# A change to a kernel

A Trainium2 kernel in raw Bass. Each change is traced through the code before it is run; then its result is given, and at the end why.

## The inputs

From the reference program:

~~~python
D_MODEL = 1024
BATCH = 1
SEQ = 256
DEPTH = 2
HEAD_DIM = 64
BLOCK = 128
LRU_WIDTH = D_MODEL // 2
LRU_BLOCKS = 8
LRU_BLOCK = LRU_WIDTH // LRU_BLOCKS
CONV_WIDTH = 4
LRU_C = 8.0
FOX_HEADS = (D_MODEL // 2) // HEAD_DIM
DIL_HEADS = (D_MODEL // 2) // HEAD_DIM
DIL_PATTERN = ((128, 1), (512, 4), (2048, 16))
SWA_Q_HEADS = (D_MODEL // 2) // HEAD_DIM
SWA_KV_HEADS = 2
SWA_WINDOW = 128
MEM_LEN = 256
XA_HEADS = 4
XA_HEAD_DIM = D_MODEL // XA_HEADS
D_FF = 4 * D_MODEL
ROPE_THETA = 10000.0
EPS = 1e-6
N_EVEN = (DEPTH + 1) // 2
N_ODD = DEPTH // 2
FOX_W = FOX_HEADS * HEAD_DIM
DIL_W = DIL_HEADS * HEAD_DIM
SWA_QW = SWA_Q_HEADS * HEAD_DIM
SWA_KW = SWA_KV_HEADS * HEAD_DIM
AB_IN = 2 * LRU_WIDTH + 3 * FOX_W + FOX_HEADS
AB_MIX = LRU_WIDTH + FOX_W
CD_IN = 3 * DIL_W + SWA_QW + 2 * SWA_KW
CD_MIX = DIL_W + SWA_QW
DEPTH_2 = 1
GRID_W = 64
N_Q_HEADS = 8
N_KV_HEADS = 2
ATTN_WIDTH = N_Q_HEADS * HEAD_DIM
KV_WIDTH = N_KV_HEADS * HEAD_DIM
Q_BLOCK = 128
DN_HEADS = 8
def setup_inputs(seed=0):
    out = dict(first_inputs(seed))
    for name, value in second_inputs(seed + 1).items():
        if name != "x":
            out[name + "_2"] = value
    return out
def setup_inputs(seed=0):
    import zlib
    import numpy as np
    out = dict(_drawn_inputs(seed))
    spreads = {}
    factors = {'lru_b_a': 8.0,
     'lru_b_i': 3.425,
     'cd_sink': 8.0,
     'xa_norm': 3.073,
     'b_ada_2': 5.005,
     'norm1_w_2': 3.358,
     'q_norm_w_2': 8.0,
     'k_norm_w_2': 8.0,
     'dn_norm_w_2': 7.719,
     'norm2_w_2': 3.332}
    for name, (base, spread) in spreads.items():
        noise = np.random.default_rng([zlib.crc32(name.encode()), seed]).standard_normal(out[name].shape)
        drawn = base * np.exp(spread * noise) if base else spread * noise
        out[name] = __import__('jax').numpy.asarray(drawn.astype(out[name].dtype))
    for name, factor in factors.items():
        out[name] = (out[name] * factor).astype(out[name].dtype)
    return out
~~~

## The kernel

This version passes the check below. Parts that the changes do not touch are left out, as marked.

~~~python
import math
from contextlib import ExitStack
import numpy as np
import concourse.bass as bass
from concourse import mybir
F32 = mybir.dt.float32
ALU = mybir.AluOpType
ACT = mybir.ActivationFunctionType
AX = mybir.AxisListType
P = 128
S = 256
D = 1024
DC = D // P
TT = S // P
# ... lines 15 to 17 left out
NE = 16
CAP = 2 * S // NE
EG = P // CAP
NG = NE // EG
# ... lines 22 to 26 left out
COLS = {}
# ... lines 28 to 36 left out
CONS = {}
NCON = 0
for _name, _n in (("ones", P), ("eps", 1), ("ident", P), ("rot2", P),
# ... lines 40 to 44 left out
def constants():
    c = np.zeros((P, NCON), np.float32)
    def put(name, a):
        at, n = CONS[name]
        a = np.asarray(a, np.float32).reshape(a.shape[0], -1)
        c[:a.shape[0], at:at + n] = a
    i = np.arange(P)
    put("ident", np.eye(P))
    put("ones", np.ones((P, P)))
# ... lines 54 to 87 left out
    put("slot", np.broadcast_to(np.arange(CAP), (P, CAP)))
# ... lines 89 to 133 left out
def program(nc, a, out, plan):
    ctx = ExitStack()
    with ctx:
        def sb(name, n):
            return ctx.enter_context(nc.sbuf_tensor(name, [P, n], F32))
        def sem(name):
            return ctx.enter_context(nc.semaphore(name))
        ring = sb("ring", SLOTS * UNIT)
        xTt, hTt, side = sb("xT", DC * S), sb("hT", DC * S), sb("side", 2080)
        cols, cons, small_w = sb("cols", NCOL), sb("cons", NCON), sb("small_w", 64 + 256 + 128)
        arena, lru_w_, rtp = sb("arena", 13104), sb("lru_w", 1024), sb("root_pairs", 1024)
        more, rt, rs, sml = sb("more", 1280), sb("root", S), sb("rstd", S), sb("sml", 760)
        pb = ctx.enter_context(nc.psum_tensor("pb", [P, 8, 512], F32))
        def view(t, at, *shape):
            v = t[:, at:at + math.prod(shape)]
# ... lines 149 to 153 left out
        def col(name, i=0, n=1):
            at = COLS[name][0] + i
            return cols[:, at:at + n]
        def con(name, *shape):
            return view(cons, CONS[name][0], *(shape or (CONS[name][1],)))
        ident, ones, eps = con("ident"), con("ones"), con("eps")
# ... lines 160 to 162 left out
        w_f, w_ba, w_rt = view(small_w, 0, DC, 8), view(small_w, 64, DC, 32), view(small_w, 320, DC, NE)
        xT, hT, memT = view(xTt, 0, DC, S), view(hTt, 0, DC, S), view(side, 0, DC, S)
# ... lines 165 to 202 left out
        rw = [more[0:NE, S * i:S * (i + 1)] for i in range(4)]
# ... lines 204 to 213 left out
        nmx, den, es, mxr = small(2, 2), small(2, 2), small(2, 2), small(2, 2)
        csil, modc, g1s, g2s, wq8, hgt1 = small(8), small(48), small(8), small(8), small(1), small(8)
        beta, gl, gct, ekd = small(2, NE), small(2, NE), small(2, NE), small(2, NE)
        sp_a = [small(2, NE) for _ in range(4)]
        alog = small(NE)
        betaF, betaS = small(2, 4, 2), small(2, 4, 2)
        aff, selc, raff = small(2, NE), small(2, NE), small(2)
        top8, warm, eps2, gg, spare = small(8), small(1), small(1), small(8), small(4)
# ... lines 222 to 237 left out
        def slot_ap(u):
# ... lines 239 to 241 left out
            t, at = slot_at(slot_of[u])
            if u >= NDENSE:
                return [t[:, at + i * UNIT // 2:at + (i + 1) * UNIT // 2] for i in range(2)]
            return t[:, at:at + (nr // P) * ncol].rearrange("p (c n) -> p c n", n=ncol)
        ESLOT = [ASLOT, TSLOT, SLOTS, R1, SLOTS + 1, LSLOT, R0, GSLOT, SPLIT]
        for e in range(NE):
            for j in range(NU):
                units.append((a["w_experts"][NU * e + j], D, 512))
                slot_of.append(ESLOT[(NU * e + j) % len(ESLOT)])
        nth = [slot_of[:u + 1].count(slot_of[u]) for u in range(len(units))]
        sga, sgd = view(ring, GSLOT * UNIT, DC, S), view(ring, GSLOT * UNIT + DC * S, DC, S)
        loaded = [sem(f"slot_loaded{i}") for i in range(SLOTS + 3)]
        filled = [sem(f"bank_filled{i}") for i in range(8)]
        freed = [sem(f"bank_freed{i}") for i in range(8)]
        small_w_in, filler_ready = sem("small_weights_loaded"), sem("filler_rows")
# ... lines 257 to 262 stand in the diff
        sum_ready, raw_ready = sem("squares_summed"), sem("raw_rows")
        mn_ready = sem("mem_normed")
        pads, uc_ready, gin_ready, gth_ready = sem("pads_zeroed"), sem("u_convolved"), sem("gelu_inner"), sem("gelu_tanh")
        hb_ready, ly_ready, la_ready = sem("half_biases"), sem("lru_exponent"), sem("lru_decay")
        lw_ready, lx_ready, lru_out = sem("lru_ratio"), sem("lru_root"), sem("lru_out")
        sp_abs, sp_exp, f_ready = sem("softplus_abs"), sem("softplus_exp"), sem("forget_cumulated")
        rot_ready = sem("rotated")
        mx_ready, p_ready, pn_ready, pt_ready = sem("row_max"), sem("probs_raw"), sem("probs_scaled"), sem("probs_turned")
        hid_ready = sem("mlp_squared")
        c_tanh, c_ready, ada_ready = sem("c_tanh"), sem("c_silu"), sem("modulation_rows_summed")
        cin_ready, cv_ready, cvt_ready, cvs_ready = sem("conv_in"), sem("convolved"), sem("conv_tanh"), sem("conv_silu")
        l2_sq, l2_ready = sem("head_squares"), sem("head_normed")
        ba_th, g_ready, gc_ready, gx_ready = sem("beta_tanh"), sem("log_decay"), sem("cumulated"), sem("decay_rate")
        dd_ready, dec_ready, er_ready = sem("decay_diff"), sem("decay_exp"), sem("decay_row_exp")
        kg_ready, kd_ready, ekd_ready, ekx_ready = sem("decayed_kq"), sem("decayed_k_rows"), sem("tile_decay"), sem("tile_exp")
        dn_ready, dzt_ready = sem("delta_gated"), sem("dz_tanh")
        mg_ready = sem("merged")
        rt_mx, rt_e, aff_ready = sem("router_max"), sem("router_exp"), sem("affinity")
        sel_ready, P_ready, PG_ready = sem("selection"), sem("one_hot"), sem("one_hot_gated")
        eth_ready, eg_ready, hg_ready = sem("expert_tanh"), sem("expert_gate"), sem("expert_hidden")
        fin_out = sem("result_chunks")
        dve_step, act_step = sem("dve_step"), sem("act_step")
        blocks_out, blocks_in, inv_out = sem("blocks_stored"), sem("blocks_loaded"), sem("inverses_stored")
        tc_in, tt_in, t64_in = sem("small_inverses_loaded"), sem("diagonals_loaded"), sem("wide_inverses_loaded")
        one_ready, tt_zero, t64_zero, solved = sem("identity"), sem("diagonals_zeroed"), sem("wide_zeroed"), sem("solved")
        inv_ready, s_zero = sem("head_roots_inverted"), sem("states_zeroed")
# ... lines 289 to 308 left out
        def wide_sum(k):
            return wsum[2][:, k, :] if k < 3 else rs[:, :]
        NORMS = ("ab", "mem", "xa0", "mlp0", "cd", "xa1", "mlp1", "final", "n1", "n2")
        SUMMED = ("mem", "xa0", "mlp0", "cd", "xa1", "mlp1", "final")
        FOLDED = ("mlp0", "cd", "mlp1")
        def raw(k):
            return (lru_w_, rtp)[k // 4][:, S * (k % 4):S * (k % 4) + S]
# ... lines 316 to 321 left out
        def copied(eng, *names):
            for name in names:
                b, _, use = fillings[name]
                eng.wait_ge(freed[b], use)
# ... lines 326 to 335 left out
        def _(pe):
            at, bank, hs = [0], [0], [0]
            def fill(name, b=None):
                if b is None:
                    b = bank[0]
                    bank[0] = (b + 1) % 4
                if taken[b]:
                    pe.wait_ge(freed[b], taken[b])
                taken[b] += 1
                fillings[name] = (b, None, taken[b])
                return pb[:, b, :]
            def mark(ins, name, complete=True, u=None):
                b, _, use = fillings[name]
                marks[b] += 1
                ins.then_inc(filled[b], 1)
                if complete:
                    fillings[name] = (b, marks[b], use)
                if u is not None:
                    unit_read[u] = (b, marks[b])
            def take():
                while at[0] in ada_units:
                    at[0] += 1
                u = at[0]
                at[0] += 1
                pe.wait_ge(loaded[slot_of[u]], landed(u))
                return slot_ap(u), u
            def mm(o, l, r, st, sp):
                return nc.tensor.matmul(o, l, r, start=st, stop=sp)
# ... lines 364 to 367 left out
            def columns(tag, rhs, kc=DC, ready=None, middle=None, banks=(None, None), order=None):
                w, u = take()
                nt = w.shape[2] // P
                for b in range(0, nt, 2):
                    ps = fill(f"{tag}{b // 2}", banks[b // 2])
                    for j in range(2):
                        for i, k in enumerate(order or range(kc)):
                            if ready is not None and b == 0 and j == 0:
                                ready(i)
# ... lines 377 to 381 left out
            def raw_columns(tag, norm_tag):
                base = 8 * FOLDED.index(norm_tag)
                columns(tag, raw, ready=lambda i: pe.wait_ge(raw_ready, base + i + 1), middle=norm_tag,
                        order=FINISHED if norm_tag == "cd" else None)
            def norm_of_sum(tag, squares_=sq, b=None):
                ps = fill(f"norm_{tag}", b)
                pe.wait_ge(sum_ready, SUMMED.index(tag) + 1)
                mark(mm(ps[:, 0:S], ones, squares_[:, 0, :], True, True), f"norm_{tag}")
            def rows(tag, lhs, w, u, c0, n):
                for t in range(TT):
# ... lines 392 to 395 left out
                    mark(last, f"{tag}{t}", u=u if t == TT - 1 else None)
            def twice(tag, w):
                for g in range(2):
                    ps = fill(f"{tag}{g}")
                    for k in range(DC):
                        last = mm(ps[:, 0:S], w[:, k, g * P:(g + 1) * P], hT[:, k, :], k == 0, k == DC - 1)
                    mark(last, f"{tag}{g}")
            def norm(tag, sq=sq):
                ps = fill(f"norm_{tag}")
                for c in range(DC):
                    pe.wait_ge(norm_sq, 8 * NORMS.index(tag) + c + 1)
                    last = mm(ps[:, 0:S], ones, sq[:, c, :], c == 0, c == DC - 1)
                mark(last, f"norm_{tag}")
            gate_unit = [None, None]
            def gates(n, part, parts, b=None):
# ... lines 411 to 415 left out
                for m in range(2 * DC * part // parts, 2 * DC * (part + 1) // parts):
                    j, k = divmod(m, DC)
                    c = 2 * (n % 2) + j
                    last = mm(ps[:, j * S:(j + 1) * S], w[:, k, c * P:(c + 1) * P], hT[:, k, :], k == 0, k == DC - 1)
# ... lines 420 to 455 left out
            def paired(items, ready, between):
                def scores(item):
                    stage, p = item
                    if p == 0:
                        ready[stage]()
                    ps = [fill(f"s{first(item) + e}", 4 + e) for e in range(2)]
                    last = [None, None]
                    for qb in range(2):
# ... lines 464 to 468 left out
                        if stage == "fox":
                            for e in range(2):
                                at_ = HD * e + 2 * p + e
                                pick = ident[half(e), at_:at_ + 1].broadcast_to([HD, P])
# ... lines 473 to 509 left out
            def attention(stage, ready, between=None):
# ... lines 511 to 618 left out
            ready = chunk_wait(h_ready)
# ... lines 620 to 647 left out
            def cross(layer):
                columns(f"xk{layer}_0_", raw, ready=lambda k: pe.wait_ge(mn_ready, 9 * layer + k + 1), banks=(5, 6))
# ... lines 650 to 677 left out
                ready = chunk_wait(h_ready)
# ... lines 679 to 696 left out
            def mlp(layer):
                raw_columns(f"up{layer}_0_", f"mlp{layer}")
                ready = chunk_wait(h_ready)
# ... lines 700 to 704 left out
                for i in range(8):
# ... lines 706 to 735 left out
                    if i in (5, 7):
                        for f in (2, 3, 0, 1):
                            ps = fill(f"dn{layer}_{i // 4 - (i == 5)}_{f}", f)
                            for t in range(TT):
# ... lines 740 to 744 left out
            ready = chunk_wait(h_ready)
            def turned(*rs):
                for r in rs:
# ... lines 748 to 752 left out
            columns("cd_kc", hT, ready=ready)
            turned(0, 1)
            w, u = take()
            rows("cd_vc", hT, w, u, 0, 512)
            turned(2, 3)
            columns("cd_qd", hT)
# ... lines 759 to 761 left out
            rows("cd_vd", hT, w, u, 2 * P, P)
# ... lines 763 to 777 left out
            mm(sums[0][:, 0:S], ones, sq[:, 0, :], True, False)
            mm(sums[1][:, 0:S], ones, raw(0), True, False)
            mm(sums[1][:, 0:S], epsm, sq[:, 0, :], False, False)
            pe.wait_ge(norm_sq, 8 * NORMS.index("final") + 16)
            mm(sums[1][:, 0:S], ones, raw(FINISHED[7]), False, False)
            mark(mm(sums[1][:, 0:S], epsm, sq[:, FINISHED[7], :], False, True), "norm_n1")
            mark(mm(sums[0][:, 0:S], ones, sq[:, FINISHED[7], :], False, True), "norm_final")
            ready = chunk_wait(h_ready)
            ps = fill("ba")
            for t in range(TT):
                for k in range(DC):
                    if t == 0:
                        ready(k)
                    last = mm(ps[:, 32 * t:32 * t + 32], hT[:, k, t * P:(t + 1) * P], w_ba[:, k, :], k == 0, k == DC - 1)
            mark(last, "ba")
            columns("dk", hT)
            columns("dq", hT)
            columns("aq", hT)
            pe.wait_ge(g_ready, 1)
            ps = fill("gc")
            for t in range(TT):
                for d in range(2):
                    mm(ps[:, 16 * t + 8 * d:16 * t + 8 * d + 8], cum[:, d, :], gl[:, t, 8 * d:8 * d + 8], True, True)
                last = mm(ps[:, 32 + 16 * t:48 + 16 * t], ones, gl[:, t, :], True, True)
# ... lines 802 to 808 left out
            def head_spread(tag, order, inverse, count, b=None):
                pe.wait_ge(inv_ready, count)
                for r in order:
                    ps = fill(f"{tag}{r}", None if b is None else b + r)
                    for j in range(2):
                        c = 2 * (2 * r + j)
                        for i in range(2):
                            last = mm(ps[half(i), j * S:(j + 1) * S], ident[0:16, c + i:c + i + 1].broadcast_to([16, HD]),
# ... lines 817 to 822 left out
            head_spread("l2", (2, 3, 0, 1), rs[0:16, :], 1)
            rows("av", hT, w, u, 2 * P, P)
            def triangle(h):
                r, c = half(h), h // 2
                ps = fill(f"kk{h}", 4 + 2 * (h % 2))
                for t in range(TT):
# ... lines 829 to 833 left out
                for d in range(2):
                    for t in range(TT):
                        j = 2 * d + t
                        last = mm(ps[:, j * P:(j + 1) * P],
                                  gl[:, t, 8 * d + h:8 * d + h + 1].broadcast_to([P, P]), cum[:, d, :], True, True)
                mark(last, f"gr{h}")
            copied(pe, *(f"l2{r}" for r in range(4)))
            for i, tag in enumerate(("dv", "dz")):
                w, u = take()
                for c in range(4):
# ... lines 844 to 847 left out
                    for k in range(DC):
                        last = mm(ps[:, j * S:(j + 1) * S], w[:, k, c * P:(c + 1) * P], hT[:, k, :], k == 0, k == DC - 1)
# ... lines 850 to 865 left out
            for i in range(2):
                for t in range(TT):
# ... lines 868 to 872 left out
            def one(b, rows_, at, n, l, r):
                return mm(pb[rows_, b, at:at + n], l, r, True, True)
# ... lines 875 to 929 left out
            copied(pe, *(f"tok{i}{t}" for i in range(2) for t in range(TT)))
# ... lines 931 to 958 left out
            for b in range(2):
                ps = [fill(f"do{e}{b}", (0, 6)[e] + b) for e in range(2)]
                for c in (2 * b, 2 * b + 1):
                    for t in range(TT):
# ... lines 963 to 974 left out
            for b in range(4):
                ps = fill(f"au{b}")
                for j in range(2):
                    for k in range(4):
                        last = mm(ps[:, j * S:(j + 1) * S], w[:, k, (2 * b + j) * P:(2 * b + j + 1) * P], gaT[:, k, :], k == 0, k == 3)
                mark(last, f"au{b}", u=u if b == 3 else None)
                if b == 0:
# ... lines 982 to 987 stand in the diff
                ps = fill(f"du{b}")
                for j in range(2):
                    for k in range(4):
                        last = mm(ps[:, j * S:(j + 1) * S], w[:, k, (2 * b + j) * P:(2 * b + j + 1) * P], dnT[:, k, :], k == 0, k == 3)
                mark(last, f"du{b}", u=u if b == 3 else None)
            columns("wo0_", sga, ready=lambda k: pe.wait_ge(mg_ready, k // 2 + 1))
            columns("wo1_", sga)
            norm("n2")
# ... lines 996 to 1006 stand in the diff
                    for c in range(4):
                        last = nc.tensor.transpose(ps[:, c * P:(c + 1) * P], hT[:, 4 * i + c, t * P:(t + 1) * P], ident)
                    mark(last, f"h2_{t}{i}")
            pe.wait_ge(aff_ready, 1)
            ps = fill("affT")
            for t in range(TT):
                last = nc.tensor.transpose(ps[0:NE, t * P:(t + 1) * P], aff[:, t, :], ident)
# ... lines 1014 to 1019 left out
            for t in range(TT):
                last = nc.tensor.transpose(ps[:, 16 * t:16 * t + 16], rw[2][:, t * P:(t + 1) * P], ident[0:NE, 0:NE])
# ... lines 1022 to 1024 left out
            def gather(g, i, b=None):
                ps = fill(f"xe{g}{i}", b)
                for c in range(4):
                    for t in range(TT):
# ... lines 1029 to 1035 left out
            for e in range(NE):
                gate_up(e)
                turn_gates(e)
                if e % EG < 2 and e < NE - EG:
# ... lines 1040 to 1043 left out
        def full(eng, name):
            b, m, _ = fillings[name]
            eng.wait_ge(filled[b], m)
            return pb[:, b, :], freed[b]
# ... lines 1048 to 1052 left out
        def _(sp):
# ... lines 1054 to 1077 left out
            sp.dma_start(xT, a["xT"].rearrange("(c p) t -> p c t", p=P)).then_inc(x_in, 16)
            sp.wait_ge(x_in, 16)
            for u in range(len(units)):
# ... lines 1081 to 1093 left out
                if u == NDENSE + ESLOT.index(SPLIT):
                    full(sp, "norm_n2")
# ... lines 1096 to 1104 left out
                t, at = slot_at(slot_of[u])
                n = nr // P * ncol
                sp.dma_start(t[:, at:at + n], w[:, 0:n]).then_inc(loaded[slot_of[u]], 16)
# ... lines 1108 to 1111 left out
            for c in range(4):
                sp.wait_ge(fin_out, c + 1)
                sp.dma_start(out.rearrange("(c p) t -> p c t", p=P)[:, 2 * c:2 * c + 2, :],
                             xT[:, 2 * c:2 * c + 2, :]).then_inc(out_sent, 16)
            sp.wait_ge(out_sent, 64)
        @block.gpsimd
        def _(pool):
# ... lines 1119 to 1122 left out
            for c in range(DC):
                nc.gpsimd.tensor_scalar(raw(c), memT[:, c, :], col("mem_norm1", c), None, ALU.mult).then_inc(mn_ready, 1)
# ... lines 1125 to 1151 left out
            for d in range(2):
                ins = nc.gpsimd.tensor_tensor(d_kd[:, d, :, :], ktok[:, d, :].rearrange("p (h x) -> p h x", h=8),
                                              ekd[:, d, 8 * d:8 * d + 8].unsqueeze(2).broadcast_to([P, 8, HD]), ALU.mult)
# ... lines 1155 to 1158 left out
        def _(act):
            def fn(o, i, f, **kw):
                return nc.scalar.activation(o, i, f, **kw)
# ... lines 1162 to 1175 left out
                    fn(dst[:, c, :], src[:, c, :], ACT.Square).then_inc(norm_sq, 1)
            def pair_squares(tag):
                for i in range(4):
                    copied(act, f"{tag}{i // 2}_{i % 2}")
                    fn(sq[:, 2 * i:2 * i + 2, :], xT[:, 2 * i:2 * i + 2, :], ACT.Square).then_inc(norm_sq, 2)
            def root(tag):
                ps, free = full(act, f"norm_{tag}")
                fn(rt[:, :], ps[:, 0:S], ACT.Sqrt, scale=1.0 / D, bias=eps).then_inc(free, 1)
# ... lines 1184 to 1191 stand in the diff
            def residual(tag):
                return [f"{tag}{c // 4}_{c % 4 // 2}" for c in range(DC)]
            pcount = [0]
            def gates(n):
                ps, free = full(act, f"sg{n // 2}_{n % 2}")
                dst = (sga, sgd)[n // 4]
                fn(dst[:, 2 * (n % 4):2 * (n % 4) + 2, :], pairs(ps), ACT.Tanh, scale=0.5).then_inc(free, 1)
            def paired(items, out_of, more_=None):
                def exps(item):
                    stage, p = item
                    for e in range(2):
                        n = first(item) + e
                        act.wait_ge(mx_ready, n + 1)
                        for qb in range(2):
                            row = pr2[:, n % 4, qb, 0:P if qb == 0 else S]
                            ins = fn(row, row, ACT.Exp, bias=nmx[:, e, qb:qb + 1], accum_out=den[:, e, qb:qb + 1])
                        if stage == "swa":
                            ins = fn(es[:, e, :], nmx[:, e, :], ACT.Exp, bias=col("sink", 2 * p + e))
# ... lines 1210 to 1222 left out
            def attention(stage, out_of):
                h0, heads, wide = FIRST_HEAD[stage], HEADS[stage], stage in WIDE
                def exps(h):
# ... lines 1226 to 1229 left out
                    for qb in range(2):
                        ins = fn(pr[:, e, qb, :], pairs(ps)[:, qb, :], ACT.Exp, bias=nmx[:, e, qb:qb + 1],
                                 accum_out=den[:, e, qb:qb + 1])
# ... lines 1233 to 1250 left out
            squares(xT)
# ... lines 1252 to 1254 left out
            fn(sp_t[1], sp_t[0], ACT.Exp, scale=-1.0).then_inc(sp_exp, 1)
# ... lines 1256 to 1260 left out
            fn(fz[1], fz[0], ACT.Exp, scale=-1.0).then_inc(sp_exp, 1)
# ... lines 1262 to 1264 left out
            for c in range(4):
                ps, free = full(act, f"lr{c}")
                fn(l_r[:, c, :], ps[:, 0:S], ACT.Tanh, scale=0.5, bias=hba[:, c:c + 1])
                fn(l_i[:, c, :], ps[:, S:2 * S], ACT.Tanh, scale=0.5, bias=hbi[:, c:c + 1]).then_inc(free, 1)
# ... lines 1269 to 1272 left out
            fn(l_a, l_r, ACT.Exp, scale=-1.0)
# ... lines 1274 to 1277 left out
            fn(warm, eps, ACT.Exp)
            for i in range(2):
                copy(f"ab_k{i}", kT[:, 2 * i:2 * i + 2, :], pairs)
            for t in range(TT):
                copy(f"ab_v{t}", vt[:, t, 0:512])
            def mem_squares(i):
                if i in (1, 2):
                    act.wait_ge(mem_in, 16)
                    c = 4 * i - 4
                    fn(hT[:, c:c + 4, :], memT[:, c:c + 4, :], ACT.Square).then_inc(norm_sq, 4)
# ... lines 1288 to 1304 left out
            def mlp(layer):
# ... lines 1306 to 1310 left out
                for i in range(2):
# ... lines 1312 to 1317 left out
                    for c in FINISHED[4 * i:4 * i + 4]:
                        copied(act, f"dn{layer}_{c // 4}_{c % 4}")
                        if layer == 0:
                            fn(sq[:, c, :], xT[:, c, :], ACT.Square).then_inc(norm_sq, 1)
                        else:
                            fn(sq[:, c, :], xT[:, c, :], ACT.Square)
                            fn(raw(c), xT[:, c, :], ACT.Square, scale=col("final_norm", c)).then_inc(norm_sq, 2)
# ... lines 1325 to 1329 left out
            for t in range(TT):
# ... lines 1331 to 1335 left out
            for t in range(TT):
# ... lines 1337 to 1341 left out
            fn(rt[:, :], ps[:, 0:S], ACT.Sqrt, scale=1.0 / D, bias=eps2).then_inc(free, 1)
            ps, free = full(act, "norm_final")
            fn(raw(1), ps[:, 0:S], ACT.Sqrt, scale=1.0 / D, bias=eps).then_inc(free, 1)
            shift(0)
            def head_squares(dst, src_):
                fn(dst, src_, ACT.Square).then_inc(l2_sq, 1)
            def head_root(tag, dst, scale):
                ps, free = full(act, f"{tag}_sum")
                fn(dst, ps[0:16, 0:S], ACT.Sqrt, scale=scale, bias=eps[0:16, :]).then_inc(free, 1)
# ... lines 1351 to 1354 left out
            fn(beta, ps[:, 0:64].rearrange("p (t n) -> p t n", t=2)[:, :, 0:NE], ACT.Tanh, scale=0.5).then_inc(ba_th, 1)
# ... lines 1356 to 1359 left out
            fn(sp_a[1], sp_a[0], ACT.Exp, scale=-1.0).then_inc(sp_exp, 1)
            fn(alog, col("a_log", 0, NE), ACT.Exp).then_inc(sp_exp, 1)
# ... lines 1362 to 1376 left out
            head_root("l2", rt[0:16, :], 0.25)
# ... lines 1378 to 1382 left out
            fn(ekd, ekd, ACT.Exp).then_inc(ekx_ready, 1)
            for t in range(TT):
                copy(f"av{t}", gv[:, t, :], lambda ps: ps[:, 0:P])
            for h in range(8):
# ... lines 1387 to 1390 left out
                fn(two, two, ACT.Exp).then_inc(dec_ready, 1)
                for d in range(2):
                    ins = fn(d_qg[r, 2 * c + d, :], fours(ps)[r, 2 * d + second(d), :], ACT.Exp)
# ... lines 1394 to 1406 left out
            for t in range(TT):
                copy(f"tok0{t}", ktok[:, t, :])
            for t in range(TT):
# ... lines 1410 to 1426 left out
            for e in range(2):
                copy(f"st{e}", d_S[half(e), e, :, :], lambda ps: ps[half(e), :].rearrange("p (n x) -> p n x", n=8))
            for b in range(2):
                for e in range(2):
                    copy(f"do{e}{b}", d_o[half(e), 2 * b:2 * b + 2, :], lambda ps: pairs(ps[half(e), :]))
            for r in range(2):
                copied(act, f"do0{r}", f"do1{r}")
                head_squares(osq[:, 2 * r:2 * r + 2, :], d_o[:, 2 * r:2 * r + 2, :])
# ... lines 1435 to 1448 stand in the diff
            copy("xe00", xe[:, 0, 0:4, :], fours)
            for e in range(NE):
                ps, _ = full(act, f"gu{e}")
                fn(tg[:, e % 2, :], ps[:, 0:S], ACT.Tanh, scale=0.5).then_inc(eth_ready, 1)
                copy(f"pg{e}", PGq[:, e % 2, :], lambda ps: ps[:, 0:S])
                if e % EG < 2 and e < NE - EG:
                    g, i = 1 + e // EG, e % EG
                    copy(f"xe{g}{i}", xe[:, g % 2, 4 * i:4 * i + 4, :], fours)
# ... lines 1457 to 1459 left out
        def _(dve):
# ... lines 1461 to 1466 left out
            def invert(tag):
                copied(dve, f"norm_{tag}")
                link(V.reciprocal(rs[:, :], rt[:, :]))
            def by_rstd(n):
                return rs[:, :].unsqueeze(1).broadcast_to([P, n, S])
            def norm(tag, gain, dst=None, signal=None):
                invert(tag)
                for c in range(DC):
                    V.scalar_tensor_tensor((hT if dst is None else dst)[:, c, :], xT[:, c, :], gain(c), rs[:, :],
                                           ALU.mult, ALU.mult).then_inc(h_ready if signal is None else signal, 1)
            def shifted_norm(tag, gain):
                invert(tag)
                for c in range(DC):
                    V.scalar_tensor_tensor(hT[:, c, :], xT[:, c, :], gain[:, c:c + 1], rs[:, :], ALU.mult, ALU.mult
                                           ).then_inc(hs_ready, 1)
            def add(tag, gain=None):
                for i in range(4):
                    name = f"{tag}{i // 2}_{i % 2}"
                    ps, free = full(dve, name)
                    V.tensor_tensor(xT[:, 2 * i:2 * i + 2, :], xT[:, 2 * i:2 * i + 2, :], pairs(ps), ALU.add).then_inc(free, 1)
                    if gain is not None:
                        copied(dve, name)
                        for c in (2 * i, 2 * i + 1):
                            V.tensor_scalar(raw(c), xT[:, c, :], gain(c), None, ALU.mult).then_inc(raw_ready, 1)
# ... lines 1491 to 1496 left out
            def log1p(t, e_count, res, z):
                dve.wait_ge(sp_exp, e_count)
                link(V.tensor_scalar(t[0], t[1], 2.0, None, ALU.add))
                link(V.reciprocal(t[0], t[0]))
# ... lines 1501 to 1508 left out
            def paired(items, more_=None):
                for item in items:
                    stage, p = item
                    for e in range(2):
                        n = first(item) + e
                        ps, free = full(dve, f"s{n}")
                        for qb in range(2):
                            nk = P if qb == 0 else S
                            start = col("sink", 2 * p + e) if stage == "swa" else NEG
                            ins = V.tensor_tensor_reduce(
                                out=pr2[:, n % 4, qb, 0:nk], in0=ps[:, qb * S:qb * S + nk],
                                in1=con(CAUSAL[stage], 2, S)[:, qb, 0:nk],
                                scale=1.0, scalar=start, op0=ALU.add, op1=ALU.max, accum_out=mxr[:, e, qb:qb + 1])
                        ins.then_inc(free, 1)
                        copied(dve, f"s{n}")
                        V.tensor_scalar(nmx[:, e, :], mxr[:, e, :], -1.0, None, ALU.mult).then_inc(mx_ready, 1)
                    for e in range(2):
# ... lines 1526 to 1530 left out
                        link(V.reciprocal(den[:, e, :], den[:, e, :]))
# ... lines 1532 to 1537 left out
            def attention(stage, between=None):
                h0, heads = FIRST_HEAD[stage], HEADS[stage]
                def row_max(h):
                    n = h0 + h
                    ps, free = full(dve, f"s{n}")
                    V.tensor_reduce(nmx[:, n % 2, :], pairs(ps), AX.X, ALU.max, negate=True).then_inc(mx_ready, 1)
                def scale(h):
# ... lines 1545 to 1547 left out
                    link(V.reciprocal(den[:, e, :], den[:, e, :]))
# ... lines 1549 to 1604 left out
            link(V.reciprocal(l_i, l_i))
# ... lines 1606 to 1614 left out
            def sum_memory():
                dve.wait_ge(norm_sq, 8 * NORMS.index("mem") + 8)
                link(V.tensor_tensor(hT[:, 0:4, :], hT[:, 0:4, :], hT[:, 4:8, :], ALU.add))
                link(V.tensor_tensor(hT[:, 0:2, :], hT[:, 0:2, :], hT[:, 2:4, :], ALU.add))
                V.tensor_tensor(hT[:, 0, :], hT[:, 0, :], hT[:, 1, :], ALU.add).then_inc(sum_ready, 1)
            paired(FOX, sum_memory)
            invert("mem")
            for c in range(DC):
                V.scalar_tensor_tensor(raw(c), memT[:, c, :], col("mem_norm0", c), rs[:, :], ALU.mult, ALU.mult).then_inc(mn_ready, 1)
# ... lines 1624 to 1669 left out
            def collect_values(layer, i):
                banks = [fillings[f"pv{layer}_{i}_{j}"][0] for j in range(4)]
                p = [pb[:, b, :] for b in banks]
                c11, c12, c21, c22 = (vt[:, t, 512 * i + S * f:512 * i + S * (f + 1)] for t in range(TT) for f in range(2))
# ... lines 1674 to 1701 left out
            def modulated(i):
                ps, free = full(dve, f"ada{i}")
                V.tensor_tensor(modc[:, 4 * i:4 * i + 4], ps[:, 0:4], col("b_ada", 4 * i, 4), ALU.add).then_inc(free, 1)
            def mlp(layer, gain=None):
# ... lines 1706 to 1735 left out
                for at, c in enumerate(FINISHED):
# ... lines 1737 to 1741 left out
                    V.tensor_tensor(xT[:, c, :], xT[:, c, :], ps[:, 0:S], ALU.add).then_inc(free, 1)
                    if gain is not None:
                        copied(dve, name)
                        V.tensor_scalar(raw(c), xT[:, c, :], gain(c), None, ALU.mult).then_inc(raw_ready, 1)
                        if at > 1:
                            add_square(at - 1)
                    elif at > 1:
                        add_both(at - 1)
# ... lines 1750 to 1801 left out
            def add_both(at):
                c = FINISHED[at]
                dve.wait_ge(norm_sq, 8 * NORMS.index("final") + 2 * at + 2)
                for first_, other in ((sq[:, 0, :], sq[:, c, :]), (raw(0), raw(c))):
                    ins = V.tensor_tensor(first_, first_, other, ALU.add)
                    if at < DC - 2:
                        link(ins)
                if at == DC - 2:
                    ins.then_inc(sum_ready, 1)
            def add_square(at):
                c = FINISHED[at]
                dve.wait_ge(norm_sq, 8 * NORMS.index("cd") + at + 1)
                ins = V.tensor_tensor(sq[:, 0, :], sq[:, 0, :], sq[:, c, :], ALU.add)
                if at < DC - 1:
# ... lines 1816 to 1818 left out
            def rotate(name, z, dst, cs, sn, ta, tb):
                ps, free = full(dve, name)
                both = lambda t: con(t).unsqueeze(1).broadcast_to([P, 2, S])
# ... lines 1822 to 1843 left out
            link(V.reciprocal(rs[:, :], rt[:, :]))
            for c in range(DC):
                V.scalar_tensor_tensor(hT[:, c, :], xT[:, c, :], gg[:, c:c + 1], rs[:, :], ALU.mult, ALU.mult).then_inc(hs_ready, 1)
# ... lines 1847 to 1849 left out
            dve.wait_ge(hs_ready, 8)
            link(V.reciprocal(rs[:, :], raw(1)))
            for c in range(DC):
                V.scalar_tensor_tensor(xT[:, c, :], xT[:, c, :], col("final_norm", c), rs[:, :], ALU.mult, ALU.mult)
# ... lines 1854 to 1866 left out
            def head_inverse(tag, dst, src_):
                copied(dve, f"{tag}_sum")
                V.reciprocal(dst, src_).then_inc(inv_ready, 1)
            ps, free = full(dve, "ba")
            dve.wait_ge(ba_th, 1)
            for t in range(TT):
                ins = V.tensor_tensor(sp_a[3][:, t, :], ps[:, 32 * t + 16:32 * t + 32], col("dt_bias", 0, NE), ALU.add)
# ... lines 1874 to 1884 left out
            for t in range(TT):
                ins = V.scalar_tensor_tensor(gl[:, t, :], sp_a[1][:, t, :], -1.0, alog, ALU.mult, ALU.mult)
# ... lines 1887 to 1896 left out
            head_inverse("l2", rs[0:16, :], rt[0:16, :])
# ... lines 1898 to 1908 left out
            def triangle(h):
# ... lines 1910 to 1912 left out
                kq = ps[:, 2 * P:4 * P].rearrange("p (t c) -> p t c", t=2).unsqueeze(1).broadcast_to([P, 2, 2, P])
# ... lines 1914 to 1944 left out
            def substitute(j):
                n, w = NB - 1 - j, j + 1
                tmp = s_tmp[:, 0:n * w].rearrange("p (a b) -> p a b", a=n)
                link(V.tensor_tensor(tmp, lower[:, j + 1:NB, j:j + 1].broadcast_to([P, n, w]),
                                     result[:, j:j + 1, 0:w].broadcast_to([P, n, w]), ALU.mult))
# ... lines 1950 to 1982 left out
            def by_beta(v, e):
                return v[:, e, :, :].rearrange("p c d -> p (c d)").unsqueeze(2).broadcast_to([P, 8, HD])
# ... lines 1985 to 1997 left out
            V.scalar_tensor_tensor(g2s, modc[:, 32:40], 1.0, col("norm2", 0, 8), ALU.add, ALU.mult)
            link(V.tensor_scalar(hgt1, modc[:, 16:24], 0.5, None, ALU.mult))
            head_inverse("on", rs[0:16, :], rt[0:16, :])
# ... lines 2001 to 2007 left out
            for tag, dst in (("au", sga), ("du", sgd)):
                for b in range(4):
                    ps, free = full(dve, f"{tag}{b}")
                    z = dst[:, 2 * b:2 * b + 2, :]
                    n = b + (0 if tag == "au" else 4)
                    copied(dve, f"sg{n // 2}_{n % 2}")
                    V.scalar_tensor_tensor(z, z, 1.0, pairs(ps), ALU.add, ALU.mult).then_inc(free, 1)
# ... lines 2015 to 2020 stand in the diff
                    c = 2 * i + j
# ... lines 2022 to 2032 stand in the diff
            ins.then_inc(aff_ready, 1)
            ps, free = full(dve, "affT")
            V.tensor_copy(rw[0], ps[0:NE, 0:S]).then_inc(free, 1)
            copied(dve, "affT")
            for r in range(CAP // 8):
                now = rw[0] if r == 0 else rw[1]
                link(V.max(top8[0:NE, :], now))
                link(V.match_replace(rw[1], top8[0:NE, :], now, -1.0))
# ... lines 2041 to 2045 left out
            V.tensor_copy(selc, ps[:, 0:32].rearrange("p (t n) -> p t n", t=2)).then_inc(free, 1)
            copied(dve, "selT")
            def by_slot(v):
                return v.unsqueeze(2).broadcast_to([P, NE, CAP])
            for t in range(TT):
                ins = V.tensor_tensor(Ph[:, t, :].rearrange("p (e r) -> p e r", e=NE),
                                      con("slot").unsqueeze(1).broadcast_to([P, NE, CAP]), by_slot(selc[:, t, :]), ALU.is_equal)
            ins.then_inc(P_ready, 1)
            dve.wait_ge(P_ready, 1)
            def gated(e):
                if e > 1:
                    full(dve, f"pg{e - 2}")
                V.tensor_tensor(Pq[:, e % 2, :].rearrange("p (t q r) -> p t q r", t=TT, q=4),
                                Ph[:, :, e * CAP:(e + 1) * CAP].unsqueeze(2).broadcast_to([P, TT, 4, CAP]),
                                aff[:, :, e:e + 1].unsqueeze(3).broadcast_to([P, TT, 4, CAP]), ALU.mult).then_inc(PG_ready, 1)
# ... lines 2061 to 2064 left out
            for e in range(NE):
# ... lines 2066 to 2073 left out
                if e + 2 < NE:
                    gated(e + 2)
            for i in range(4):
                ps, _ = full(dve, f"sum{i}")
                for j in range(2):
                    c = 2 * i + j
                    ins = V.scalar_tensor_tensor(xT[:, c, :], ps[:, j * S:(j + 1) * S], modc[:, 40 + c:41 + c], xT[:, c, :],
                                                 ALU.mult, ALU.add)
                ins.then_inc(fin_out, 1)
def kernel(**inputs):
# ... lines 2084 to 2088 left out
    def spread(v):
        return np.broadcast_to(v.reshape(1, -1), (P, v.size))
# ... lines 2091 to 2113 left out
    arrays = {
        "xT": np.ascontiguousarray(a["x"][0].T), "memT": np.ascontiguousarray(a["mem"][0].T),
# ... lines 2116 to 2122 left out
    up = np.stack([a["w_gate_2"][0], a["w_up_2"][0]], axis=1).reshape(NE, 2, 4, 2, P, 4, S)
    arrays["w_experts"] = np.concatenate([
        up.transpose(0, 2, 4, 3, 5, 1, 6).reshape(NE, 4, P, UNIT),
        a["w_down_2"][0].reshape(NE, 2, 4, P, D).transpose(0, 1, 3, 2, 4).reshape(NE, 2, P, UNIT)],
        axis=1).reshape(NE * 6, P, UNIT)
# ... lines 2128 to 2145 left out
~~~

## The check

Each version is built for the chip and then run in the instruction-level simulator with its race detector on. The run must end, and the outputs must be finite and agree with the reference within bounds. A version can fail by a data race, a semaphore race, a deadlock, NaN or inf, wrong values, a read of memory that it has not written, or a refusal by the build. The simulator fills memory that was never written with NaN and refuses most reads of bytes that still belong to an earlier tile. The race detector takes semaphore waits and drains, with what follows from them, as order. Queue order serves between TensorE's matmuls and transposes, except in the row-tile case below; on another engine it does not order a compute instruction's write after an earlier compute instruction's read, whatever the distance. It also counts as data races, when nothing orders them, two engines on one PSUM bank and 32-partition quadrant, reads included; two matmuls from different row tiles of one tiling mode into one bank and quadrant; and two Pool instructions in which different Q7 cores both read or both write the same 16 partitions, the cores being counted from each operand's start partition. A wait on an engine's compute instruction covers its earlier compute instructions. Most reads of SBUF or PSUM bytes last written under another tensor's name are refused, padding included.

## Change 1, to the kernel above

~~~diff
--- before.py
+++ after.py
@@ -257,6 +257,7 @@
         small_in, late_in, lru_w_in = sem("small_loaded"), sem("constants_loaded"), sem("lru_w_loaded")
         x_in, mem_in, out_sent = sem("x_loaded"), sem("mem_loaded"), sem("out_sent")
         hs_ready = sem("h_scaled")
+        z_ready, r_inverted, rt_exp = sem("router_rows"), sem("router_factor"), sem("router_powers")
         vw_ready, vh_ready, vp_ready, v_ready = sem("value_weights_summed"), sem("memory_summed"), sem("value_copied"), sem("values")
         ws_ready, q_copied, q_ready = sem("weights_and_rows_summed"), sem("first_product_copied"), sem("quarters")
         norm_sq, h_ready = sem("norm_squares"), sem("h_ready")
@@ -982,6 +983,10 @@
                     head_sums("on", [(c, osq[:, c, :], 8 + c // 2) for c in range(4)], 5)
                 if b == 1:
                     head_spread("on", range(2), rs[0:16, :], 3, 5)
+            ps = fill("shift_logits")
+            for k in range(DC):
+                last = mm(ps[:, 0:NE], modc[:, 24 + k:25 + k].broadcast_to([P, P]), w_rt[:, k, :], k == 0, k == DC - 1)
+            mark(last, "shift_logits")
             pe.wait_ge(dn_ready, 2)
             w, u = take()
             for b in range(4):
@@ -996,11 +1001,18 @@
             ready = chunk_wait(h_ready)
             ps = fill("router")
             for k in range(DC):
-                ready(k)
+                pe.wait_ge(z_ready, k + 1)
                 for t in range(TT):
-                    last = nc.tensor.matmul(ps[:, 16 * t:16 * t + 16], hT[:, k, t * P:(t + 1) * P], w_rt[:, k, :],
+                    last = nc.tensor.matmul(ps[:, 16 * t:16 * t + 16], raw(k)[:, t * P:(t + 1) * P], w_rt[:, k, :],
                                             start=k == 0 and t == 0, stop=k == DC - 1, skip_group_check=True)
             mark(last, "router")
+            pe.wait_ge(r_inverted, 1)
+            ps = fill("factor")
+            for t in range(TT):
+                last = mm(ps[:, t:t + 1], rs[0:1, t * P:(t + 1) * P], ones[0:1, 0:1], True, True)
+            mark(last, "factor")
+            for k in range(DC):
+                ready(k)
             for t in range(TT):
                 for i in range(2):
                     ps = fill(f"h2_{t}{i}")
@@ -1184,8 +1196,8 @@
                 if tag in ("xa0", "cd", "xa1"):
                     fn(warm, eps, ACT.Exp)
             shifted = [0]
-            def shift(at):
-                for c in range(DC):
+            def shift(at, first_=0, end_=DC):
+                for c in range(first_, end_):
                     shifted[0] += 1
                     act.wait_ge(hs_ready, shifted[0])
                     fn(hT[:, c, :], hT[:, c, :], ACT.Identity, bias=modc[:, at + c:at + c + 1]).then_inc(h_ready, 1)
@@ -1435,14 +1447,13 @@
             head_root("on", rt[0:16, :], 1.0 / HD)
             squares(xT, residual("wo"))
             root("n2")
-            shift(24)
             fn(warm, eps, ACT.Exp)
+            shift(24, 0, 4)
             act.wait_ge(rt_mx, 1)
-            ps, free = full(act, "router")
             for t in range(TT):
-                ins = fn(aff[:, t, :], ps[:, NE * t:NE * t + NE], ACT.Exp, bias=nmx[:, 0, t:t + 1],
-                         accum_out=raff[:, t:t + 1])
-            ins.then_inc(free, 1)
+                ins = fn(aff[:, t, :], selc[:, t, :], ACT.Exp, bias=nmx[:, 0, t:t + 1], accum_out=raff[:, t:t + 1])
+            ins.then_inc(rt_exp, 1)
+            shift(24, 4, 8)
             for t in range(TT):
                 for i in range(2):
                     copy(f"h2_{t}{i}", h2t[t][:, 512 * i:512 * (i + 1)])
@@ -2015,6 +2026,9 @@
                     if tag == "du":
                         copied(dve, f"du{b}", f"au{b}")
                         V.tensor_tensor(sga[:, 2 * b:2 * b + 2, :], sga[:, 2 * b:2 * b + 2, :], z, ALU.add).then_inc(mg_ready, 1)
+            ps, free = full(dve, "shift_logits")
+            V.tensor_copy(alog, ps[:, 0:NE]).then_inc(free, 1)
+            copied(dve, "shift_logits")
             for i in range(4):
                 ps, free = full(dve, f"wo{i // 2}_{i % 2}")
                 for j in range(2):
@@ -2022,11 +2036,28 @@
                     ins = V.scalar_tensor_tensor(xT[:, c, :], ps[:, j * S:(j + 1) * S], hgt1[:, c:c + 1], xT[:, c, :],
                                                  ALU.mult, ALU.add)
                 ins.then_inc(free, 1)
-            shifted_norm("n2", g2s)
-            ps, _ = full(dve, "router")
-            V.tensor_reduce(nmx[:, 0, :], ps[:, 0:32].rearrange("p (t n) -> p t n", t=2), AX.X, ALU.max,
-                            negate=True).then_inc(rt_mx, 1)
+                copied(dve, f"wo{i // 2}_{i % 2}")
+                for c in (2 * i, 2 * i + 1):
+                    V.tensor_scalar(raw(c), xT[:, c, :], g2s[:, c:c + 1], None, ALU.mult).then_inc(z_ready, 1)
+            copied(dve, "norm_n2")
+            V.reciprocal(rs[:, :], rt[:, :]).then_inc(r_inverted, 1)
+            dve.wait_ge(r_inverted, 1)
+            dve.wait_ge(z_ready, DC)
+            def normed(first_, end_):
+                for c in range(first_, end_):
+                    V.tensor_tensor(hT[:, c, :], raw(c), rs[:, :], ALU.mult).then_inc(hs_ready, 1)
+            normed(0, 4)
+            ps, free = full(dve, "factor")
+            V.tensor_copy(gg[:, 0:2], ps[:, 0:2]).then_inc(free, 1)
+            copied(dve, "factor")
+            ps, free = full(dve, "router")
+            for t in range(TT):
+                ins = V.scalar_tensor_tensor(selc[:, t, :], ps[:, NE * t:NE * t + NE], gg[:, t:t + 1], alog, ALU.mult, ALU.add)
+            ins.then_inc(free, 1)
             copied(dve, "router")
+            V.tensor_reduce(nmx[:, 0, :], selc, AX.X, ALU.max, negate=True).then_inc(rt_mx, 1)
+            normed(4, 8)
+            dve.wait_ge(rt_exp, 1)
             link(V.reciprocal(raff, raff))
             for t in range(TT):
                 ins = V.tensor_scalar(aff[:, t, :], aff[:, t, :], raff[:, t:t + 1], None, ALU.mult)
~~~

### Trace

1. The diff, hunk by hunk.
   - Hunk 1 declares `z_ready`, `r_inverted` and `rt_exp`.
   - Hunk 2 (PE) adds a fill `shift_logits` between the `au` and `du` products. It uses a rotating bank, reads `modc` columns 24 to 31 and `w_rt`, and writes `ps[:, 0:NE]`.
   - Hunk 3 (PE) makes the router read `raw(k)` under `z_ready`. It adds fill `factor` from `rs[0:1]` under `r_inverted`, and moves `ready(k)` behind it.
   - Hunk 4 (ACT) gives `shift` a range.
   - Hunk 5 (ACT) splits `shift(24)` in two. The Exp now reads `selc` and signals `rt_exp`.
   - Hunk 6 (DVE) copies `shift_logits` into `alog` after the `au`/`du` loops.
   - Hunk 7 (DVE) writes `raw(c)`, inverts the root, scales `hT` in two halves, copies `factor` into `gg`, builds logits in `selc` and takes the maximum.

2. Operands of `shift_logits`. The stationary operand is `modc[:, 24 + k:25 + k].broadcast_to([P, P])` and the moving operand is `w_rt[:, k, :]`, [128, 16]. Each output row is the sum over k and partition of shift times router weight, so all 128 partitions get the same 16 numbers. The output is 64 bytes of one bank, in one accumulation group with `start` at k = 0. Shape and meaning hold.

3. Is `modc[:, 24:32]` written before PE reads it? Beside the bank wait in `fill`, the hunk has no wait of its own. At b == 1 of the `au` loop, `head_spread("on", range(2), rs[0:16, :], 3, 5)` does `pe.wait_ge(inv_ready, 3)`. The DVE instruction behind that count follows `V.scalar_tensor_tensor(g2s, modc[:, 32:40], ...)`, and a wait covers an engine's earlier instructions. The calls `modulated(6)` and `modulated(7)` are not printed. If they precede the chunk feeding `g2s`, the order is there. No fault is visible here.

4. Which bank does the new fill take, and who releases it? `fill` does `b = bank[0]`, `bank[0] = (b + 1) % 4`, then `if taken[b]: pe.wait_ge(freed[b], taken[b])`, then `taken[b] += 1`. Call the bank given to `shift_logits` B, and let `taken[B]` be n before it. After the fill `taken[B]` is n + 1.
   - `au0` to `au3` occupy four rotating banks in turn. The calls with explicit bank 5 lie before the new fill, and whatever they do cannot alter the count after B.
   - After the new fill the printed lines are contiguous: `pe.wait_ge(dn_ready, 2)`, `w, u = take()`, `for b in range(4):`, `ps = fill(f"du{b}")`. No other fill lies between them.
   - `du0` takes B+1, `du1` B+2, `du2` B+3 (all mod 4), and `du3` takes B+4, which is B.

5. First and middle trips. The fill of `shift_logits` waits `freed[B] >= n`, where the last use is `au0`. DVE meets this when it processes `au0` with `.then_inc(free, 1)`, needing only `sg0_0` beside it. `du0`, `du1` and `du2` wait on banks last used by `au1`, `au2` and `au3`, which DVE frees in its first tag. So PE passes these three and DVE consumes them.

6. Last trip, `du3`. PE waits `freed[B] >= n + 1`. The earlier uses of B give n increments. Increment n + 1 is the one on `V.tensor_copy(alog, ps[:, 0:NE]).then_inc(free, 1)`. Where does it stand on DVE? The line `ps, free = full(dve, "shift_logits")` has the indentation of `for tag, dst in (("au", sga), ("du", sgd)):`, so it follows all eight trips. Trip 8 does `full(dve, "du3")`, which waits for `filled[B]` to reach the mark of `du3`. That mark is the `then_inc` on the last matmul of `du3`.
   - PE: the first `du3` matmul stands behind the wait for the `shift_logits` release.
   - DVE: the `shift_logits` release stands behind the wait for `du3`.
   Could a smaller mark satisfy DVE? `mark` raises `marks[b]` once for `shift_logits` and once more for `du3`, and `fillings["du3"]` holds the later value. After `shift_logits` alone `filled[B]` is one short.

7. Could another engine break the cycle? `freed[B]` is incremented once per use by the reader of that use, and the only printed reader of `shift_logits` is DVE. The TensorE reorder window does not help: the Trainium skill's tensor engine page states that only LDWEIGHTS is pulled ahead while MATMULs stay in program order. ScalarE and VectorE queues are strict FIFO, by the same page. Neither PE nor DVE can step over its wait. The cycle has two members and holds on every schedule.

8. Remaining places, briefly. The `factor` product has K = 1, with `rs[0:1, ...]` stationary and `ones[0:1, 0:1]` moving. It gives the reciprocal root per token in one column per tile, because the norm sum is alike on every partition. `r_inverted` covers the write.

9. Could the later tail lock as well? DVE emits `normed(0, 4)`, then waits for `factor`. PE waits only `z_ready` and `r_inverted` before it. ACT does `shift(24, 0, 4)`, waits `rt_mx`, and runs its Exp. DVE gives `rt_mx` before `normed(4, 8)`, and ACT then needs hs counts 5 to 8 of this norm. PE reaches `ready(7)` last. This chain is acyclic.

10. Values in that tail: logits are factor × (raw product) + `alog`, equal to the old product of the shifted rows. `selc` is written before `rt_mx`, which ACT waits on. DVE waits `rt_exp` before it touches `raff`. Nothing here comes before the stall.

11. Weighing. The finding is the slot cycle of steps 4 to 6: four rotating banks, five fills from `shift_logits` to `du3`, and a release placed after the reader of the fifth. It does not depend on timing or on omitted lines. The unseen order of `modulated` is only a possibility and would matter less. The forecast is that PE stops at the `du3` fill, DVE stops at `full(dve, "du3")`, and the run ends in a deadlock.

Verdict before the run: it deadlocks (chance of passing: 3 in 100).

### Result

The version deadlocked.

~~~text
DeadlockException: Deadlock detected!
simulate(): machine quiescent with 49 timeline(s) still parked — deadlock:
  core 0 I-4313: parked on SemWait { wait: SyncWait { sync_type: semaphore, id: 118, ant_name: Some("bank_freed1"), wait_mode: sem_ge_imm, wait_value: Some(50), wait_reg: None }, receive_overhead_ns: 29 }
  core 0 I-6259: parked on SemWait { wait: SyncWait { sync_type: semaphore, id: 110, ant_name: Some("bank_filled1"), wait_mode: sem_ge_imm, wait_value: Some(67), wait_reg: None }, receive_overhead_ns: 0 }
  core 0 I-7326: parked on SemWait { wait: SyncWait { sync_type: semaphore, id: 119, ant_name: Some("bank_freed2"), wait_mode: sem_ge_imm, wait_value: Some(50), wait_reg: None }, receive_overhead_ns: 8 }
[cut]
~~~

## Trying a fix

Step 6 found this cycle. On bank 1 the wait for `bank_freed1` to reach 50 fits PE at `du3`, and the wait for `bank_filled1` to reach 67 fits `full(dve, "du3")`. The release of `shift_logits` must come before the `du` trips on DVE.

~~~diff
--- before.py
+++ after.py
@@ -2018,4 +2018,8 @@
                                        ALU.mult, ALU.mult).then_inc(dn_ready, 1)
             for tag, dst in (("au", sga), ("du", sgd)):
+                if tag == "du":
+                    ps, free = full(dve, "shift_logits")
+                    V.tensor_copy(alog, ps[:, 0:NE]).then_inc(free, 1)
+                    copied(dve, "shift_logits")
                 for b in range(4):
                     ps, free = full(dve, f"{tag}{b}")
@@ -2027,7 +2031,4 @@
                         copied(dve, f"du{b}", f"au{b}")
                         V.tensor_tensor(sga[:, 2 * b:2 * b + 2, :], sga[:, 2 * b:2 * b + 2, :], z, ALU.add).then_inc(mg_ready, 1)
-            ps, free = full(dve, "shift_logits")
-            V.tensor_copy(alog, ps[:, 0:NE]).then_inc(free, 1)
-            copied(dve, "shift_logits")
             for i in range(4):
                 ps, free = full(dve, f"wo{i // 2}_{i % 2}")
~~~

DVE now consumes `au0` to `au3`, `shift_logits` and `du0` to `du3` in the order in which PE fills them, so the release that `du3` needs depends only on work before it. The count per bank is unchanged. What remains is what the stall hid: the reuse of `raw` storage late in the kernel, two extra steps of the bank rotation against left-out fills, and rounding of the router logits near a selection boundary. The printed tail orders each of its reads. Chance of passing: 77 in 100.

The patched version passed the check.

The pass confirms that DVE's release of `shift_logits` before the `du` trips cures the deadlock, and it shows no second fault in the simulator; the patched version was not run on a chip. The patch keeps every part of the change. Its price is that DVE meets `full(dve, "shift_logits")` before its `du` work. The hunks passed together, so none is proven alone.

## Why change 1 failed

The rule comes from the code: where `fill` waits for a bank's previous use, the reader must release that use before it waits for the next one, or for any later work of PE. Before the change, four `au` fills and four `du` fills went round four banks, and DVE read them in the order in which PE filled them, so every release preceded the next use.

A chip would hang too, since the hang page of the Trainium skill counts unsatisfiable semaphore waits as a cause; that is not run.

The trace in hindsight. The forecast was right. Steps 4 and 6 decided it, and the recount agrees with them. The deadlock itself bears out step 7, which relied on printed readers only.

Step 3 rested on left-out `modulated` calls and said so. Step 9 traced the tail without its bank reuse, and its sentence that PE waits only for `z_ready` and `r_inverted` before `factor` is false: each rotating `fill` also waits for `freed` of its bank, and `norm("n2")` waits for `norm_sq`. The failing run stopped before the tail; the pass of the patched version, which keeps the lines of steps 3 and 9 and the same bank rotation, settles both doubts in the simulator.

To carry over. When a fill is inserted into a rotating set of PSUM banks, count forward to the next fill of the same bank, and check that the reader's release of the new fill does not stand behind a wait for that later one or for anything that PE does after it.
